# A change to a kernel

A Trainium2 kernel in raw Bass. Each change is traced through the code before it is run; then its result is given, and at the end why.

## The inputs

From the reference program:

~~~python
D_MODEL = 1024
BATCH = 1
SEQ = 256
DEPTH = 2
GRID_W = 64
CTX_LEN = 256
HEAD_DIM = 64
N_SLOTS = D_MODEL // HEAD_DIM
CONV_CH = D_MODEL // 2
CONV_W = 3
NA_HEADS = N_SLOTS // 2
NA_ROWS = 8
NA_COLS = 16
SWA_HEADS = N_SLOTS // 2
SWA_KV_HEADS = max(1, SWA_HEADS // 4)
SWA_WINDOW = 128
BLOCK = 128
DIFF_HEADS = N_SLOTS // 4
D_FF = 256 * math.ceil(8 * D_MODEL / 3 / 256)
N_EXPERTS = 8
TOP_K = 2
D_FF_EXPERT = D_FF // 2
ROPE_THETA = 10000.0
EPS = 1e-6
NEG = -1e30
N_EVEN = (DEPTH + 1) // 2
N_ODD = DEPTH // 2
NA_W = NA_HEADS * HEAD_DIM
EV_Q = 3 * CONV_CH + NA_W
EV_KV = 2 * NA_W
EV_OUT = CONV_CH + NA_W
C_Q = SWA_HEADS * HEAD_DIM
C_KV = SWA_KV_HEADS * HEAD_DIM
D_QK = DIFF_HEADS * 2 * HEAD_DIM
D_V = DIFF_HEADS * 2 * HEAD_DIM
OD_Q = C_Q + D_QK
OD_KV = 2 * C_KV + D_QK + D_V
OD_OUT = C_Q + D_V
NORM_EPS = 1e-6
D_FF_2 = 2816
CONV_CH_2 = 1024
CONV_WIDTH = 31
SSM_D_INNER = 1024
SSM_HEAD_DIM = 64
SSM_HEADS = SSM_D_INNER // SSM_HEAD_DIM
SSM_GROUPS = 2
def setup_inputs(seed=0):
    out = dict(first_inputs(seed))
    for name, value in second_inputs(seed + 1).items():
        if name != "x":
            out[name + "_2"] = value
    return out
def setup_inputs(seed=0):
    import zlib
    import numpy as np
    out = dict(_drawn_inputs(seed))
    spreads = {}
    factors = {'ev_q_g': 8.0,
     'ev_k_g': 8.0,
     'ev_rpb': 8.0,
     'od_cq_g': 8.0,
     'od_ck_g': 8.0,
     'od_sink': 8.0,
     'od_dq_g': 6.592,
     'od_dk_g': 3.808,
     'od_lam_q1': 2.892,
     'od_lam_k2': 4.086,
     'od_subln_g': 3.364,
     'conv_dw_b_2': 2.708,
     'conv_ln_b_2': 5.211,
     'ssm_conv_b_2': 3.173}
    for name, (base, spread) in spreads.items():
        noise = np.random.default_rng([zlib.crc32(name.encode()), seed]).standard_normal(out[name].shape)
        drawn = base * np.exp(spread * noise) if base else spread * noise
        out[name] = jnp.asarray(drawn.astype(out[name].dtype))
    for name, factor in factors.items():
        out[name] = (out[name] * factor).astype(out[name].dtype)
    return out
~~~

## The kernel

This version passes the check below. Parts that the changes do not touch are left out, as marked.

~~~python
from contextlib import ExitStack
import concourse.bass as bass
from concourse import mybir
import numpy as np
F32 = mybir.dt.float32
F32R = mybir.dt.float32r
ACT = mybir.ActivationFunctionType
ALU = mybir.AluOpType
AX = mybir.AxisListType
P = 128
TOK = 256
NT = TOK // P
D = 1024
KD = D // P
N = 512
# ... lines 16 to 19 left out
FF = 2816
# ... lines 21 to 27 left out
    def __init__(self, n=0):
        self.n = n
        self.turn = None
        self.per = 0
    def at(self, ahead=0):
        if self.turn is None:
            return self.n + ahead
        return self.turn * self.per + (self.n + ahead)
def twice(count, ahead):
    if count.turn is None:
        return 2 * count.n + ahead
    return count.turn * (2 * count.per) + (2 * count.n + ahead)
class Turns:
    def __init__(self, turn, times, counts):
        self.times = times
        self.start = [(c, c.n, per) for c, per in counts]
        for c, per in counts:
            c.turn, c.per = turn, per
# ... lines 46 to 50 left out
    def __init__(self, eng, sem, plan, key):
        self.eng, self.sem, self.plan, self.key, self.n = eng, sem, plan, key, 0
    def put(self, ins, name=None):
        ins.then_inc(self.sem, 1)
        self.n += 1
        for each in name if isinstance(name, tuple) else (name,):
            if each:
                self.plan["new"][each] = (self.key, self.n)
        return ins
    def link(self, ins, name=None):
        self.put(ins, name)
        self.eng.wait_ge(self.sem, self.n)
# ... lines 63 to 66 left out
    after = (i[:, None] > i[None, :]) * 1.0
# ... lines 68 to 71 left out
    ctx = np.repeat(pick[:, 1:2], P, 1)
    e = np.arange(EXPERTS)
    before = np.broadcast_to((e[None, :] < e[:, None]).reshape(1, -1) * 1.0, (P, EXPERTS * EXPERTS))
# ... lines 75 to 91 left out
    flat = lambda a: np.ascontiguousarray(np.asarray(a, np.float32).reshape(P, -1))
# ... lines 93 to 97 left out
def program(nc, a, out, plan):
    plan["new"] = {}
    old = plan["old"]
    ctx = ExitStack()
    sems = {}
    def sem(name):
        if name not in sems:
            sems[name] = ctx.enter_context(nc.semaphore(name))
        return sems[name]
    def sb(name, shape, dt=F32):
        return ctx.enter_context(nc.sbuf_tensor(name, shape, dt))
    h = sb("h", [P, NT, D])
    hc = sb("hc", [P, NT, D])
# ... lines 111 to 114 left out
    xhi = sb("xhi", [P, KD, TOK], F32R)
    xlo = sb("xlo", [P, KD, TOK], F32R)
    tmp = sb("tmp", [P, NT, D])
# ... lines 118 to 120 left out
    ident, upto, after = kb[:, 0:P], kb[:, P:2 * P], kb[:, 2 * P:3 * P]
    pick_lat, pick_ctx = kb[:, 3 * P:4 * P], kb[:, 4 * P:5 * P]
    before = kb[:, 5 * P:5 * P + 64]
    pick = kb[:, 5 * P + 64:5 * P + 66]
    from0, from1 = kb[:, 5 * P + 66:5 * P + 66 + TOK], kb[:, 5 * P + 67:5 * P + 67 + TOK]
    cols = sb("cols", [P, 5, P])
    mod = sb("mod", [P, 4, KD, 2])
    scal = sb("scal", [P, 2, KD, 2])
    mod1 = sb("mod1", [P, 4, KD, 2])
    scal1 = sb("scal1", [P, 2, KD, 2])
    ss = sb("ss", [P, 96])
# ... lines 132 to 155 left out
        return got
# ... lines 157 to 163 stand in the diff
    OQ, QK = 1024, 1792
    R_O = region("o", pl=([P, NT, OW], F32), pc=([P, NT, OW - OQ], F32), sq=([P, NT, QK], F32),
# ... lines 166 to 176 left out
    R_M = region("m", hhi=([P, FT, TOK], F32R), hlo=([P, FT, TOK], F32R), xmhi=([P, NT, D], F32R),
# ... lines 178 to 186 left out
    psum = [ctx.enter_context(nc.psum_tensor(f"bank{i}", [P, N], F32)) for i in range(8)]
    G, U, O, T = psum[0:2], psum[2:4], psum[4:6], psum[6:8]
# ... lines 189 to 213 left out
    class Load:
        def __init__(self, eng):
            self.eng, self.r = eng, Count()
        def unit(self, src, kt, n):
            slot = self.r.n % RAWS
            if self.r.n >= RAWS:
                self.eng.wait_ge(sem("w_lo"), twice(self.r, 2 - 2 * RAWS))
# ... lines 221 to 227 left out
        def __init__(self, eng, high):
            self.eng, self.high = eng, high
            self.r = Count()
            self.used = Count()
            self.total = old.get("units", (0, 10 ** 6))[1]
            self.beside, self.steps, self.tiles_out = None, 0, 0
            self.shapes, self.until = {}, None
        def with_(self, beside):
            self.beside, self.steps = beside, 0
# ... lines 237 to 251 left out
                    self.eng.wait_ge(sem("w_used"), twice(self.r, j - 3))
# ... lines 253 to 263 left out
                self.eng.wait_ge(sem("w_used"), twice(self.used, 0))
# ... lines 265 to 273 left out
            work(lambda: self.eng.wait_ge(sem("w_used"), twice(self.used, 0)))
# ... lines 275 to 285 left out
        def __init__(self, eng):
            self.eng, self.r = eng, Count()
            self.needs = {}
            self.tiles_out = 0
        def tile_by_tile(self, xh, xl, k0, kt, n, banks, start, stop, mark=False):
# ... lines 291 to 307 left out
                        ins.then_inc(sem("w_used"), 1)
# ... lines 309 to 335 left out
                ins.then_inc(sem("w_used"), 1)
# ... lines 337 to 345 left out
    PER_PAIR = 4
# ... lines 347 to 350 left out
    def load_ffn(ld, w1, w3, w2, f):
# ... lines 352 to 357 left out
        if f == FF:
            with ld.eng.Fori(1, full) as i:
                turns = Turns(i - 1, full - 1, [(ld.r, PER_PAIR)])
                for w in (w1, w3):
                    for k0 in (0, 4):
                        src = w[k0 * P:(k0 + 4) * P, bass.ds(i * N, N)].rearrange("(k p) n -> p k n", p=P)
# ... lines 364 to 372 left out
    CHUNKS = FF // N + 1
# ... lines 374 to 381 left out
    class Ffn:
        def __init__(self, eng, stream):
            self.eng, self.s = eng, stream
            self.pairs, self.ys = Count(1), Count(1)
            self.raw = False
# ... lines 387 to 391 left out
    class FfnPe(Ffn):
        def turn_over(self, n):
            self.eng.wait_ge(sem("product_ready"), self.pairs.at(0))
            self.eng.wait_ge(sem("turned_lo"), self.pairs.at(-1))
# ... lines 396 to 399 left out
            ins.then_inc(sem("turned"), 1)
        def pair(self, n, former, also=None):
            self.eng.wait_ge(sem("silu_done"), self.pairs.at(0))
# ... lines 403 to 407 left out
            self.s.unit(xhi, xlo, 4, 4, n, G, False, True)
            self.eng.wait_ge(sem("product_ready"), self.pairs.at(0))
            self.eng.wait_ge(sem("y_done"), self.ys.at(0))
# ... lines 411 to 417 stand in the diff
                self.eng.wait_ge(sem("y_done"), self.ys.at(0))
                if c == 1:
                    self.eng.wait_ge(sem("product_ready"), self.pairs.at(0))
                last = len(down_spans(f, c)) - 1
                for n, (k0, kt) in enumerate(down_spans(f, c)):
                    if c == 0:
                        self.eng.wait_ge(sem("turned_lo"), self.pairs.at(0 if k0 + kt > last_tile else -1))
                    if by_tile and c and n == last:
                        self.s.tile_by_tile(hhi, hlo, k0, kt, N, banks, False, True, True)
                        continue
# ... lines 428 to 433 stand in the diff
            def work():
                self.eng.wait_ge(sem("turned"), self.pairs.at(0))
                if not isinstance(tile, int):
                    self.eng.wait_ge(sem("turned"), 1)
# ... lines 438 to 445 left out
        def pair(self, n, former, tile, roots=None):
            def silu():
                self.eng.wait_ge(sem("product_ready"), self.pairs.at(0))
                if roots:
                    roots()
                for t in range(NT):
                    ins = nc.scalar.activation(sg[:, t, 0:n], G[t][:, 0:n], ACT.Silu,
                                               scale=row_root(t) if self.raw else 1.0)
                ins.then_inc(sem("silu_done"), 1)
# ... lines 455 to 459 left out
        def down(self, f, post=None):
            ws = widths(f)
            last = len(spans(f // P)) - 1
            for c, banks in enumerate((O, U)):
                for n, _ in enumerate(spans(f // P)):
                    if post and c and n == last:
                        self.s.last(lambda done: post(c, banks, done))
                        continue
                    self.s.step(self.turned_hi(ws[-1], (len(ws) - 1) * 4) if c == n == 0
                                else (lambda: post(c, banks)) if post and n == last else None)
            self.ys.n += 2
    class FfnDve(Ffn):
        def turned_lo(self, n, tile):
            def work():
                self.eng.wait_ge(sem("turned_hi"), self.pairs.at(0))
                for b in range(0, n, TOK):
# ... lines 476 to 478 left out
                    flat = "p k t -> p (k t)"
# ... lines 480 to 483 left out
        def pair(self, n, former, tile, also=None, roots=None):
            def product():
                self.eng.wait_ge(sem("silu_done"), self.pairs.at(1))
# ... lines 487 to 500 left out
        def down(self, f, post=None):
# ... lines 502 to 506 left out
                        post(c, banks).then_inc(sem("y_done"), 1)
# ... lines 508 to 510 left out
                    ins.then_inc(sem("y_done"), 1)
# ... lines 512 to 515 left out
                            self.eng.sem_inc(sem("y_done"), 1)
# ... lines 517 to 526 left out
    row_root = lambda t: ss[:, 92 + t:93 + t]
# ... lines 528 to 546 left out
        def __init__(self, eng, key):
            self.eng, self.key = eng, key
            self.chain = Chain(eng, sem(f"{key}_done"), plan, key)
            self.put, self.link = self.chain.put, self.chain.link
            self.outs = Count()
        def after(self, *names):
            for name in names:
                if plan["dry"]:
                    continue
                key, n = old[name]
                self.eng.wait_ge(sem(f"{key}_done"), n)
    def blocks(cols_, order):
        return order or range(0, cols_, N)
    def project_load(ld, w, k, cols_, first=0, extra=None, order=None):
        for i, c0 in enumerate(blocks(cols_, order)):
            ld.columns(w, k, first + c0, min(N, cols_ - c0))
            if extra:
                extra(i)
    def project_pe(e, s, xs, cols_, tag, extra=None, order=None, by_tile=False):
# ... lines 566 to 568 left out
                e.eng.wait_ge(sem("out_done"), e.outs.n - 2)
# ... lines 570 to 582 left out
    def project_act(e, s, k, cols_, to, extra=None, post=None, order=None, scale=None, roots=None):
# ... lines 584 to 589 left out
                    e.eng.sem_inc(sem("out_done"), 1)
# ... lines 591 to 596 left out
                ins.then_inc(sem("out_done"), 1)
# ... lines 598 to 600 left out
                    e.eng.sem_inc(sem("out_done"), 1)
# ... lines 602 to 606 left out
    def project_dve(e, s, k, cols_, extra=None, post=None, order=None):
        for i, c in enumerate(blocks(cols_, order)):
            banks = (G, U, O)[e.outs.n % 3]
            for u in range(k // P // 4):
                if post and c + N >= cols_ and u == k // P // 4 - 1:
                    s.last(lambda done: post(1, banks, done))
                    continue
                s.step((lambda: post(c // N, banks)) if post and u == k // P // 4 - 1 else None)
            e.outs.n += 1
            if extra:
                extra(i)
# ... lines 618 to 635 left out
    xf = y[:, :, :].rearrange("p t d -> p (t d)").rearrange("p (k c) -> p k c", k=KD)
# ... lines 637 to 639 left out
        pairs = [G, U, O]
        pairs.pop(e.outs.n % 3)
        return pairs[0] + pairs[1]
    def norm_act(e, src, tag, scale, shift, *deps):
        banks = norm_banks(e, tag[:3] == "in_")
        rms_act(e, src, tag, *deps)
        for k in range(KD):
            if k % 2 == 0:
                e.after(f"{tag}:xT{k // 2}")
            bank = banks[k // 2][:, (k % 2) * TOK:(k % 2) * TOK + TOK]
            bias = shift(k) if shift else 0.0
            e.put(nc.scalar.activation(xf[:, k, :], bank, ACT.Identity, bias=bias, scale=scale(k)),
                  f"{tag}:xf{k}")
    def norm_pool(e, tag):
        roots_pool(e, tag)
    def norm_dve(e, src, tag, to=None):
# ... lines 656 to 668 left out
    def norm_pe(e, tag, *deps):
        banks = norm_banks(e, tag[:3] == "in_")
        e.after(*deps)
        for t in range(NT):
            e.after(f"{tag}:xn{t}")
            for b in range(4):
                for k in range(2):
                    c = k * TOK + t * P
                    kk = 2 * b + k
                    ins = nc.tensor.transpose(banks[b][:, c:c + P], tmp[:, t, kk * P:kk * P + P], ident)
                if t == NT - 1:
                    e.put(ins, f"{tag}:xT{b}")
    def turn_banks(e, tag, posted):
        taken = {None: (), "ffn": (1,), "proj": ((e.outs.n - 1) % 3,)}[posted]
        first = e.outs.n % 3 if tag[:3] == "in_" else 0
# ... lines 684 to 686 left out
        banks = turn_banks(e, tag, posted)
# ... lines 688 to 704 left out
        banks = turn_banks(e, tag, posted)
# ... lines 706 to 725 left out
        banks = turn_banks(e, tag, posted)
# ... lines 727 to 742 left out
    def raw_pool(e, tag):
        for t in range(NT):
            e.after(f"{tag}:ss{t}")
            e.link(nc.gpsimd.tensor_scalar(row_root(t), row_root(t), EPS, None, ALU.add))
            e.link(nc.gpsimd.tensor_tensor(row_root(t), row_root(t), mhalf[:, 0:1], ALU.pow), f"{tag}:root{t}")
    def follow(e, s, tag, pairs=4):
        for b in range(pairs):
            s.needs[2 * b] = lambda b=b: e.after(f"{tag}:x{b}")
    row1, gates1 = R_F["row"], R_F["gates1"]
# ... lines 752 to 767 left out
        part, c0 = c // 2, c * N % D
        to = row1[0:4, c % 2, :] if has_columns(c) else gates1[0:4, part // 3, c0:c0 + N]
        e.put(nc.scalar.activation(to, O[c % 2][0:4, :], ACT.Copy), f"mod1 row{c}")
    def chunk_columns_dve(e, c):
        e.after(f"mod1 cols_ps{c}")
        part, k0 = c // 2, c % 2 * 4
        bias = cols[:, 4, 8 * part + k0:8 * part + k0 + 4].rearrange("p (k o) -> p k o", o=1).broadcast_to([P, 4, 2])
# ... lines 775 to 783 left out
    def dense_mod_pe(e, f, first):
        former = None
        for j, n in enumerate(widths(FF)):
            turn_columns = (lambda c=first + j - 1: chunk_columns_pe(e, c)) \
                if j and has_columns(first + j - 1) else None
            f.pair(n, former, turn_columns)
# ... lines 790 to 796 stand in the diff
            f.pair(n, former, (j - 1) * 4)
            f.s.step()
            f.s.step(lambda: chunk_act(e, first + j))
# ... lines 800 to 812 left out
        for g, part in enumerate((2, 5)):
# ... lines 814 to 826 left out
    def resid_dve(e, hh, tag, outs=None, banks=GATES):
        e.after(tag + ":gate")
        if outs is not None:
            e.eng.wait_ge(sem("out_done"), outs)
# ... lines 831 to 840 left out
    def side_load(e, dst, src, name):
        e.eng.dma_start(dst, src).then_inc(sem("in_" + name), 16)
    def loaded(e, name, n=1):
        e.eng.wait_ge(sem("in_" + name), 16 * n)
# ... lines 845 to 848 left out
        for tile, row, src in prm_src:
# ... lines 850 to 882 left out
    def late(l, st, chunk_, turn_=None):
# ... lines 884 to 901 left out
        for g, part in enumerate((2, 5)):
            side_load(e, gates[4:5, g, :], a["ada_b"][l:l + 1, part * D:part * D + D], f"late{l}")
    def mod_chunk_pe(e, s):
        if e.outs.n >= 3:
            e.eng.wait_ge(sem("out_done"), e.outs.n - 2)
        bank = (G, U, O)[e.outs.n % 3][0]
# ... lines 908 to 915 left out
    def mod_pe(e, s, l, ffn):
        e.after("spad")
        e.eng.wait_ge(sem("y_done"), ffn.ys.n)
        for _ in EARLY:
            mod_chunk_pe(e, s)
        e.eng.wait_ge(sem("out_done"), e.outs.n)
# ... lines 922 to 925 left out
    def late_pe(e, s, l, st):
        def turn_():
            e.eng.wait_ge(sem("out_done"), e.outs.n - 1)
# ... lines 929 to 931 left out
    def mod_chunk_act(e, s, c):
        bank = (G, U, O)[e.outs.n % 3][0]
        part, c0 = c // 2, c * N % D
# ... lines 935 to 937 left out
        def take():
            nc.scalar.activation(to, bank[0:4, :], ACT.Copy).then_inc(sem("out_done"), 1)
# ... lines 940 to 955 left out
        for st in range(2):
            e.link(nc.vector.scalar_tensor_tensor(out=scal[:, i, :, st], in0=mod[:, 2 * i + 1, :, st],
                                                  scalar=1.0, in1=gain, op0=ALU.add, op1=ALU.mult), name)
    def mod_dve(e, s, l):
# ... lines 960 to 970 stand in the diff
            cut_pair(e, name, b)
    prob = [tmp[:, i, 0:N] for i in range(2)]
# ... lines 973 to 1036 left out
    def attn_act(e, base, items, also=None):
# ... lines 1038 to 1049 left out
    p_e, qT, kT, cT = R_E["p"], R_E["qT"], R_E["kT"], R_E["cT"]
# ... lines 1051 to 1058 left out
        for hd in range(NA_H):
# ... lines 1060 to 1069 left out
    EV_ORDER = [c * N for c in (3, 4, 0, 1, 2, 5)]
# ... lines 1071 to 1083 left out
        for hd in range(NA_H):
# ... lines 1085 to 1101 left out
    def even_root_dve(e, st, t):
        c = SS_E[st] + t * 16
        qk = p_e[:, st, t, 1536:2560].rearrange("p (h d) -> p h d", d=HD)
        e.link(nc.vector.tensor_tensor(qk, qk, over(ss[:, c:c + 16], 16, HD), ALU.mult))
    def even_gain_dve(e, st, t):
# ... lines 1107 to 1112 stand in the diff
        if i == 11:
            e.after(f"qk_e{st}:root", "gqk")
        if 11 <= i < 11 + 2 * NT:
            t, stage = (i - 11) // 2, (i - 11) % 2
            (even_root_dve, even_gain_dve)[stage](e, st, t)
    def even_ctx_dve(e, i, outs):
        if i < NT:
            if i == 0:
                e.eng.wait_ge(sem("out_done"), outs)
# ... lines 1122 to 1134 left out
    def odd_zeros_dve(e, st):
# ... lines 1136 to 1141 stand in the diff
            even_squares_act(e, 0, i - 6)
    def even_ctx_act(e, i, outs):
        if i == 4:
            even_q_out(e, 0, T)
        if i == 6:
            e.eng.wait_ge(sem("out_done"), outs + 3)
# ... lines 1148 to 1158 left out
    def turn_pairs(banks, src, at):
        for b in range(4):
            for t in range(NT):
                c = (b % 2) * TOK + t * P
                ins = nc.tensor.transpose(banks[b // 2][:, c:c + P], src(t)[:, at + b * P:at + b * P + P], ident)
        return ins
    def even_ctx_pe(e, i):
# ... lines 1166 to 1178 left out
        if i == 4:
            e.after("convT0", "qk_e:1")
            e.put(turn_pairs(T, rows_(1), 2048), "kT_ps1")
            e.eng.wait_ge(sem("out_done"), e.outs.n - 1)
# ... lines 1183 to 1245 left out
    def heads_out_act(e, tag, first=4, scale=1.0):
# ... lines 1247 to 1251 left out
    pl, pc, sq, gain, qTo, kTo, band, rope, unit_, gcos, gsin = (
        R_O[n] for n in ("pl", "pc", "sq", "gain", "qT", "kT", "band", "rope", "one", "gcos", "gsin"))
    lamv, lame, sink, nsink, sinke, sublng, router, vtop = small.values()
# ... lines 1255 to 1260 stand in the diff
            for t in range(NT):
                half = slice((hd % 2) * HD, (hd % 2) * HD + HD)
# ... lines 1263 to 1270 left out
        for hd in range(4):
# ... lines 1272 to 1279 left out
    def odd_pool(e):
# ... lines 1281 to 1286 left out
            side_load(e, lamv[:, i * HD:i * HD + HD], a[name].broadcast_to([P, HD]), "odd")
# ... lines 1288 to 1293 stand in the diff
        quarters = lambda ap: ap.rearrange("p g (a b c) -> p g a b c", a=2, b=2)
# ... lines 1295 to 1304 left out
    def odd_sums_dve(e, t, heads_, from_, to, dep, name):
        e.after(dep)
        c = to + t * heads_
        e.link(nc.vector.tensor_reduce(ss[:, c:c + heads_], by_head(sq[:, t, from_:from_ + heads_ * HD]), AX.X,
                                       ALU.add), name)
    def odd_products_dve(e, t, parts):
        for hd, n, g in parts:
            part, at = pl[:, t, hd * HD:(hd + n) * HD], hd % 16 * HD
            cos = gcos[:, t, g, :].rearrange("p (o d) -> p o d", o=1).broadcast_to([P, n, HD])
            e.put(nc.vector.tensor_tensor(by_head(cos_part[:, at:at + n * HD]), by_head(part), cos, ALU.mult))
            quad = lambda ap: ap.rearrange("p (h a b c) -> p h a b c", a=2, b=2, c=16)
            sin = gsin[:, t, g, :].rearrange("p (o a b c) -> p o a b c", o=1, a=2, b=2)
            for b in range(2):
                e.put(nc.vector.tensor_tensor(quad(sin_part[:, at:at + n * HD])[:, :, :, b, :],
                                              quad(part)[:, :, :, 1 - b, :],
                                              sin[:, :, :, b, :].broadcast_to([P, n, 2, 16]), ALU.mult))
        e.eng.wait_ge(e.chain.sem, e.chain.n)
    def odd_turn_dve(e, t, hd, n):
        at = hd % 16 * HD
        e.link(nc.vector.tensor_tensor(pl[:, t, hd * HD:(hd + n) * HD], cos_part[:, at:at + n * HD],
                                       sin_part[:, at:at + n * HD], ALU.add))
    def odd_scaled_dve(e, src, t, hd, n, c, name):
        part = by_head(src[:, t, hd * HD:(hd + n) * HD])
        e.link(nc.vector.tensor_tensor(part, part, over(ss[:, c:c + n], n, HD), ALU.mult), name)
    def odd_twins_dve(e, src, t, hd, c, to, name):
        twice_ = lambda ap, w: ap.rearrange("p (h o d) -> p h o d", h=2, o=1).broadcast_to([P, 2, 2, w])
        root = ss[:, c:c + 2].rearrange("p (h o d) -> p h o d", o=1, d=1).broadcast_to([P, 2, 2, HD])
        e.link(nc.vector.tensor_tensor(to[:, t, :].rearrange("p (h o d) -> p h o d", h=2, o=2),
# ... lines 1333 to 1344 stand in the diff
            odd_products_dve(e, 0, Q_PARTS)
        if i == 5:
            for t in range(NT):
                odd_sums_dve(e, t, 16, 0, SS_Q, f"sq_q{t}", "ss_q")
            odd_turn_dve(e, 0, 0, 16)
        if i == 6:
# ... lines 1351 to 1364 stand in the diff
            e.link(nc.scalar.activation(band[:, :, :].rearrange("p t k -> p (t k)"), kTo[:, 0, :], ACT.Copy), "band")
        if i == 4:
            e.eng.wait_ge(sem("out_done"), outs + 2)
# ... lines 1368 to 1376 left out
        if i == 4:
            e.after("ss_c")
# ... lines 1379 to 1398 stand in the diff
            for t in range(NT):
# ... lines 1400 to 1410 left out
    def odd_q_pe(e, i):
        if i < 2:
            e.after("q_o1" if i == 0 else "qoT0")
            for b in range(4):
                for t in range(NT):
                    c, k = (b % 2) * TOK + t * P, (4 * i + b) * P
                    ins = nc.tensor.transpose(T[b // 2][:, c:c + P], pl[:, t, k:k + P], ident)
            e.put(ins, f"qoT_ps{i}")
    def odd_k_pe(e):
        e.eng.wait_ge(sem("out_done"), e.outs.n)
# ... lines 1421 to 1452 left out
    def lambda_dve(e):
        for i in range(2):
            pr = lamv[:, 2 * i * HD:2 * i * HD + HD]
            e.link(nc.vector.tensor_tensor(pr, pr, lamv[:, (2 * i + 1) * HD:(2 * i + 2) * HD], ALU.mult))
            e.link(nc.vector.tensor_reduce(lame[:, i:i + 1], pr, AX.X, ALU.add), "lam dots")
        e.link(nc.vector.tensor_scalar(sublng[:, :], cols[:, 1, 104:105], 1.0 - LAM_INIT, None, ALU.mult), "sublng")
# ... lines 1459 to 1492 left out
    mhi, mlo, xmhi, xmlo, ohi, olo, sel, selT, mask, kept, turn, order, slot_of, weight, share, ids = R_M.values()
# ... lines 1494 to 1522 left out
        at = lambda i: G[0][:, 64 + 8 * i:72 + 8 * i]
# ... lines 1524 to 1581 left out
        for r, banks in enumerate(FIRST_BANKS):
# ... lines 1583 to 1601 left out
        banks = G if i else T
# ... lines 1603 to 1611 left out
    def gather_pe(e, i, r, first=None):
        n = wide(i) * P
        for banks, rows in ((first[0:2], xmhi), (first[2:4], xmlo)) if first else ((G, xmhi), (T, xmlo)):
# ... lines 1615 to 1622 left out
        for r, banks in enumerate(FIRST_BANKS):
# ... lines 1624 to 1631 left out
        for banks, x_ in ((G, xhi), (T, xlo)):
# ... lines 1633 to 1677 left out
            ins.then_inc(sem("turned"), 1)
        e.after("sel0", "rows_lo")
        for r, banks in enumerate(FIRST_BANKS):
# ... lines 1681 to 1685 left out
                e.eng.wait_ge(sem("silu_done"), f.pairs.at(0))
# ... lines 1687 to 1691 left out
                        e.eng.wait_ge(sem("y_done"), f.ys.at(0))
# ... lines 1693 to 1703 left out
                e.eng.wait_ge(sem("y_done"), f.ys.at(0))
# ... lines 1705 to 1710 left out
                e.eng.wait_ge(sem("y_done"), f.ys.at(0))
# ... lines 1712 to 1720 left out
                            e.eng.wait_ge(sem("silu_done"), f.pairs.at(0))
# ... lines 1722 to 1729 left out
        e.eng.wait_ge(sem("y_done"), f.ys.at(0))
# ... lines 1731 to 1742 left out
                e.eng.wait_ge(sem("turned"), f.pairs.at(0))
# ... lines 1744 to 1757 left out
                    ins.then_inc(sem("silu_done"), 1)
# ... lines 1759 to 1797 left out
                    e.eng.wait_ge(sem("silu_done"), f.pairs.at(1))
# ... lines 1799 to 1818 left out
                ins.then_inc(sem("y_done"), 1)
# ... lines 1820 to 1837 left out
        def post(c, banks, done=None):
# ... lines 1839 to 1853 left out
        def post(c, banks, done=None):
# ... lines 1855 to 1872 left out
        part = slice(half * N, half * N + N)
        e.link(nc.vector.scalar_tensor_tensor(out=h[:, t, part], in0=y[:, t, part], scalar=ss[:, t:t + 1],
                                              in1=h[:, t, part], op0=ALU.mult, op1=ALU.add),
               (f"{tag}:h{t}{half}", tag + ":h"))
# ... lines 1877 to 2065 left out
        e.link(nc.scalar.activation(ABS, ABS, ACT.Exp, scale=-1.0))
        e.link(nc.scalar.activation(ABS, ABS, ACT.Ln, bias=onec[:, 0:1]))
# ... lines 2068 to 2167 left out
        e.link(nc.vector.scalar_tensor_tensor(out=DT.rearrange("p t h -> p (t h)"), in0=DT.rearrange("p t h -> p (t h)"),
                                              scalar=0.0, in1=ABS.rearrange("p t h -> p (t h)"),
                                              op0=ALU.max, op1=ALU.add))
# ... lines 2171 to 2287 left out
    def dil_pe(e, i):
        if 1 <= i <= 6:
            r = i - 1
            e.eng.wait_ge(sem("out_done"), e.outs.n - 1)
# ... lines 2292 to 2340 left out
    def merge_dve(e, base):
        merge_low_dve(e, base, 1)
        merge_share_dve(e, base, 1)
        for g in range(3):
            merge_scale_dve(e, 1, g)
            if g:
                merge_add_dve(e, 1, g, tmp[:, 1, 0:N])
    def merge_act(e, t):
# ... lines 2349 to 2354 stand in the diff
    STAGES = plan["stop"]
    def on(n):
        return STAGES >= n
    with ctx:
        block = ctx.enter_context(nc.Block())
        @block.sync
        def _(sp):
            ld = Load(sp)
            mod_load(ld, 0, EARLY)
            for st in range(2):
                project_load(ld, a["ev_w_in"][0], D, 6 * N, extra=late(0, st, lambda c: mod_load(ld, 0, (c,))),
                             order=EV_ORDER)
            for _ in range(2):
                project_load(ld, a["ev_w_out"][0], D, D)
            if on(2):
# ... lines 2370 to 2377 stand in the diff
                    key, n = old["expert ids"]
# ... lines 2379 to 2405 left out
        def _(g):
            e = Engine(g, "pool")
            setup_pool(e)
# ... lines 2409 to 2428 stand in the diff
            if on(5):
                raw_pool(e, "a0")
# ... lines 2431 to 2446 left out
        def _(act):
# ... lines 2448 to 2451 left out
            for name in ("silu_done", "turned_hi"):
# ... lines 2453 to 2462 stand in the diff
            s.with_(None)
            for st in range(2):
                if st:
                    conv_u_act(e, 1, psum[4:6])
                    conv_g_act(e, 1, T)
                attn_act(e, ATT0[st], E_ITEMS[st])
# ... lines 2469 to 2484 stand in the diff
                window_sinks_act(e)
# ... lines 2486 to 2523 left out
        def _(dve):
# ... lines 2525 to 2528 left out
            for name in ("product_ready", "turned_lo", "y_done"):
# ... lines 2530 to 2539 stand in the diff
                if st == 0:
                    mod_columns_dve(e, 1, gain2(0), "late0:cols", "late0")
            e.eng.wait_ge(sem("out_done"), e.outs.n)
            s.with_(None)
            odd_zeros_dve(e, 1)
            for st, src in enumerate((h, hc)):
# ... lines 2546 to 2549 left out
                heads_out_dve(e, f"att_e{st}", 16, ATT0[st], lambda half: slice(half, 7 + half, 2))
                cut_x(e, f"cat_e{st}", range(2, 4), lambda b: f"att_e{st}:oT{b}")
# ... lines 2552 to 2566 stand in the diff
                window_sinks_dve(e, ATT0[2])
                heads_out_dve(e, "att_w", 16, ATT0[2], lambda half: slice(4 * half, 4 * half + 4))
# ... lines 2569 to 2582 left out
            if on(5):
# ... lines 2584 to 2590 left out
                e.eng.wait_ge(sem("out_done"), e.outs.n)
# ... lines 2592 to 2615 left out
        def _(pe):
            e = Engine(pe, "pe")
            s = Use(pe)
            f = FfnPe(pe, s)
            pe.sem_inc(sem("turned"), 1)
# ... lines 2621 to 2633 stand in the diff
                if st:
                    conv_pe(e, 1)
# ... lines 2636 to 2641 left out
                follow(e, s, f"cat_e{st}")
                project_pe(e, s, [(xhi, xlo, KD)], D, f"out_e{st}")
# ... lines 2644 to 2658 stand in the diff
                attn_pe(e, ATT0[3], D_ITEMS, None, "att_w:oT")
                heads_out_pe(e, "att_d")
# ... lines 2661 to 2669 left out
            if on(5):
# ... lines 2671 to 2674 left out
                e.eng.wait_ge(sem("out_done"), e.outs.n)
# ... lines 2676 to 2680 left out
            if on(6):
# ... lines 2682 to 2686 left out
                e.eng.wait_ge(sem("out_done"), e.outs.n)
# ... lines 2688 to 2694 left out
def kernel(**inputs):
# ... lines 2696 to 2699 left out
    rows, width = TOK // 64, 64
# ... lines 2701 to 2719 left out
~~~

## The check

Each version is built for the chip and then run in the instruction-level simulator with its race detector on. The run must end, and the outputs must be finite and agree with the reference within bounds. A version can fail by a data race, a semaphore race, a deadlock, NaN or inf, wrong values, a read of memory that it has not written, or a refusal by the build. The simulator fills memory that was never written with NaN and refuses most reads of bytes that still belong to an earlier tile.

## Change 1, to the kernel above

~~~diff
--- before.py
+++ after.py
@@ -157,7 +157,7 @@
     R_S = region("s", mr=([P, 2 * D], F32), prm=([P, 5, P], F32), srow=([P, P], F32),
                  ssig=([P, 2 * KD], F32))
     R_F = region("f", hhi=([P, FF // P, TOK], F32R), hlo=([P, FF // P, TOK], F32R), row=([P, 2, N], F32),
-                 gates1=([P, 2, D], F32))
+                 gates1=([P, 2, D], F32), xn=([P, NT, D], F32), xe=([P, KD, TOK], F32))
     R_E = region("e", p=([P, 2, NT, 6 * N], F32), qT=([P, 4, 2 * TOK], F32), kT=([P, 4, 2 * TOK], F32),
                  cT=([P, 4, TOK + 2], F32), bias=([P, 2, NT, TOK], F32), gqk=([P, 2 * HD], F32))
     OW = 2304
@@ -411,7 +411,7 @@
             self.s.unit(xhi, xlo, 0, 4, n, U, True, False)
             self.s.unit(xhi, xlo, 4, 4, n, U, False, True)
             self.pairs.n += 1
-        def down(self, f, by_tile=False):
+        def down(self, f, by_tile=False, also=None):
             ws = widths(f)
             last_tile = (len(ws) - 1) * 4
             for c, banks in enumerate((O, U)):
@@ -428,6 +428,8 @@
                     self.s.unit(hhi, hlo, k0, kt, N, banks, n == 0, n == last)
                     if c == 0 and n == 0:
                         self.turn_over(ws[-1])
+                    if also:
+                        also(c, n)
             self.ys.n += 2
     class FfnAct(Ffn):
         def turned_hi(self, n, tile):
@@ -790,7 +792,7 @@
             chunk_pe(e, f.s, first + j)
             former = n
         e.after(f"mod1 row{first + CHUNKS - 1}")
-        f.down(FF)
+        f.down(FF, also=lambda c, n: inside_ffn_pe(e, f, (FF1, IN_O0)[first // CHUNKS], c, n))
     def dense_mod_act(e, f, first):
         former = None
         for j, n in enumerate(widths(FF)):
@@ -960,11 +962,41 @@
         for _ in EARLY:
             mod_chunk_dve(e, s)
         mod_columns_dve(e, 0, gain1(l), f"mod{l}:cols", f"mod{l}")
-    def cut_pair(e, name, b):
+    def cut_pair(e, name, b, of=None):
+        of = xf if of is None else of
         flat = lambda ap: ap[:, 2 * b:2 * b + 2, :].rearrange("p k t -> p (k t)")
-        e.link(nc.vector.tensor_copy(flat(xhi), flat(xf)))
-        e.put(nc.vector.tensor_tensor(flat(xlo), flat(xf), flat(xhi).bitcast(F32), ALU.subtract),
+        e.link(nc.vector.tensor_copy(flat(xhi), flat(of)))
+        e.put(nc.vector.tensor_tensor(flat(xlo), flat(of), flat(xhi).bitcast(F32), ALU.subtract),
               (f"{name}:x{b}", f"{name}:x"))
+    class Early:
+        def __init__(self, tag, of, rows, turned, banks, scale, shift):
+            self.tag, self.of, self.rows, self.turned = tag, of, rows, turned
+            self.banks, self.scale, self.shift = banks, scale, shift
+        def squares_act(self, e, t):
+            e.put(nc.scalar.activation(self.rows(t), self.of[:, t, :], ACT.Square, scale=D ** -0.5,
+                                       accum_out=row_root(t)), f"{self.tag}:ss{t}")
+        def scaled_dve(self, e, t):
+            e.after(f"{self.tag}:root{t}")
+            e.put(nc.vector.tensor_scalar(self.rows(t), self.of[:, t, :], row_root(t), None, ALU.mult),
+                  f"{self.tag}:xn{t}")
+        def turn_pe(self, e, r):
+            e.after(f"{self.tag}:xe0" if r else f"{self.tag}:xn1")
+            e.put(turn_pairs(self.banks, self.rows, r * N), f"{self.tag}:xT{r}")
+        def out_act(self, e, r):
+            e.after(f"{self.tag}:xT{r}")
+            for k in range(4):
+                kk = 4 * r + k
+                e.put(nc.scalar.activation(self.turned[:, kk, :], self.banks[k // 2][:, k % 2 * TOK:k % 2 * TOK + TOK],
+                                           ACT.Identity, bias=self.shift(kk), scale=self.scale(kk)),
+                      f"{self.tag}:xe{r}")
+        def cut_dve(self, e, s, r):
+            e.after(f"{self.tag}:xe{r}")
+            e.eng.wait_ge(sem("w_used"), twice(s.used, 0))
+            for b in (2 * r, 2 * r + 1):
+                cut_pair(e, self.tag, b, self.turned)
+    def modulated(i, st, layer):
+        scal_, mod_ = (scal1, mod1) if layer else (scal, mod)
+        return lambda k: scal_[:, i, k, st:st + 1], lambda k: mod_[:, 2 * i, k, st:st + 1]
     def cut_x(e, name, pairs, dep):
         for b in pairs:
             e.after(dep(b))
@@ -1107,6 +1139,13 @@
         both = p_e[:, st, t, 1536:2560].rearrange("p (a h d) -> p a h d", a=2, d=HD)
         g = R_E["gqk"][:, :].rearrange("p (a o d) -> p a o d", a=2, o=1).broadcast_to([P, 2, 8, HD])
         e.link(nc.vector.tensor_tensor(both, both, g, ALU.mult), f"qk_e:{st}")
+    def even_lat_dve(e, s, i):
+        even_heads_dve(e, 0, i)
+        if i == 4:
+            for t in range(NT):
+                IN_E1.scaled_dve(e, t)
+        if i in (18, 19):
+            IN_E1.cut_dve(e, s, i - 18)
     def even_heads_dve(e, st, i):
         if i in (7, 8):
             even_sums_dve(e, st, i - 7)
@@ -1136,6 +1175,12 @@
         e.after(f"qT_ps{st}")
         e.link(nc.vector.memset(p_e[0:HD, st, :, 1536:2048], 0.0), f"odd zeros{st}")
     def even_lat_act(e, i, outs):
+        if i in (1, 2):
+            if i == 1:
+                loaded(e, "ctx")
+            IN_E1.squares_act(e, i - 1)
+        if i in (8, 12):
+            IN_E1.out_act(e, i // 12)
         if i in (6, 7):
             if i == 6:
                 e.eng.wait_ge(sem("out_done"), outs + 3)
@@ -1255,6 +1300,7 @@
     SS_Q, SS_L, SS_C = 2, 34, 58
     cos_part, sin_part = (flat_rows.rearrange("p k t -> p (k t)") for flat_rows in (kTo[:, 1:3, :], kTo[:, 3:5, :]))
     twin_lat, twin_ctx = sq[:, :, OQ:OQ + 4 * HD], sq[:, :, OQ + 4 * HD:OQ + 8 * HD]
+    OD_ORDER = ([c * N for c in (0, 1, 4, 2, 3)], None)
     def window_items():
         items = []
         for hd in range(8):
@@ -1288,6 +1334,7 @@
         side_load(e, sink[:, :], a["od_sink"].broadcast_to([P, 8]), "odd")
         side_load(e, router[:, :].rearrange("p (k e) -> p k e", e=EXPERTS),
                   a["moe_router"][0].rearrange("(k p) e -> p k e", p=P), "odd")
+        raw_pool(e, "in_o1")
         loaded(e, "odd", 12)
         e.link(nc.gpsimd.tensor_scalar(gain[:, 0:2, :], gain[:, 0:2, :], HD ** -0.5, None, ALU.mult))
         e.link(nc.gpsimd.tensor_scalar(nsink[:, :], sink[:, :], -1.0, None, ALU.mult), "odd loads")
@@ -1333,12 +1380,21 @@
                                        twice_(src[:, t, hd * HD:(hd + 2) * HD], HD), root, ALU.mult), name)
     Q_PARTS, K_PARTS = ((0, 8, 0), (8, 8, 1)), ((16, 2, 2), (20, 8, 3))
     def odd_q_act(e, i, outs):
-        if i in (4, 8):
-            e.eng.wait_ge(sem("out_done"), outs + i // 2)
-            for t in range(NT):
-                part = slice(0, OQ) if i == 4 else slice(OQ, QK)
-                e.put(nc.scalar.activation(sq[:, t, part], pl[:, t, part], ACT.Square), f"sq_{'qk'[i == 8]}{t}")
-    def odd_q_dve(e, i, outs):
+        if i in (1, 2):
+            e.after(f"res_f1:h{i - 1}")
+            IN_O1.squares_act(e, i - 1)
+        if i in (6, 8):
+            IN_O1.out_act(e, i // 8)
+        if i == 4:
+            e.eng.wait_ge(sem("out_done"), outs + 2)
+            for t in range(NT):
+                e.put(nc.scalar.activation(sq[:, t, 0:OQ], pl[:, t, 0:OQ], ACT.Square), f"sq_q{t}")
+    def odd_q_dve(e, s, i, outs):
+        if i == 3:
+            for t in range(NT):
+                IN_O1.scaled_dve(e, t)
+        if i in (8, 9):
+            IN_O1.cut_dve(e, s, i - 8)
         if i == 4:
             e.after("odd tables")
             e.eng.wait_ge(sem("out_done"), outs + 2)
@@ -1351,14 +1407,11 @@
             odd_products_dve(e, 1, Q_PARTS)
         if i == 7:
             odd_turn_dve(e, 1, 0, 16)
-        if i in (8, 9):
-            t = i - 8
-            e.after("q_o:root")
-            odd_scaled_dve(e, pl, t, 0, 16, SS_Q + 16 * t, f"q_o{t}")
-        if i == 9:
-            for t in range(NT):
-                odd_sums_dve(e, t, 12, OQ, SS_L, f"sq_k{t}", "ss_l")
     def odd_k_act(e, i, outs):
+        if i == 0:
+            e.eng.wait_ge(sem("out_done"), outs)
+            for t in range(NT):
+                e.put(nc.scalar.activation(sq[:, t, OQ:QK], pl[:, t, OQ:QK], ACT.Square), f"sq_k{t}")
         if i == 1:
             e.after("odd loads")
             e.put(nc.scalar.activation(unit_[:, :], ident, ACT.Copy))
@@ -1379,20 +1432,25 @@
             e.put(nc.scalar.activation(ss[:, SS_C:SS_C + 24], ss[:, SS_C:SS_C + 24], ACT.Sqrt, scale=1.0 / HD,
                                        bias=epsc[:, 0:1]), "std_c")
     def odd_k_dve(e, i, outs):
-        if i in (0, 1):
-            if i == 0:
-                e.eng.wait_ge(sem("out_done"), outs - 1)
-            odd_products_dve(e, i, K_PARTS)
+        if i == 0:
+            e.after("q_o:root")
+            for t in range(NT):
+                odd_scaled_dve(e, pl, t, 0, 16, SS_Q + 16 * t, f"q_o{t}")
+        if i == 1:
+            for t in range(NT):
+                odd_sums_dve(e, t, 12, OQ, SS_L, f"sq_k{t}", "ss_l")
+        if i in (1, 2):
+            odd_products_dve(e, i - 1, K_PARTS)
             for hd, n, _ in K_PARTS:
-                odd_turn_dve(e, i, hd, n)
-        if i in (2, 3):
-            t = i - 2
+                odd_turn_dve(e, i - 1, hd, n)
+        if i == 2:
+            lambda_dve(e)
+        if i == 3:
             e.after("k_o:root")
-            c = SS_L + 12 * t
-            odd_twins_dve(e, pl, t, 16, c, twin_lat, None)
-            odd_scaled_dve(e, pl, t, 20, 8, c + 4, "k_lat")
-        if i == 3:
-            lambda_dve(e)
+            for t in range(NT):
+                c = SS_L + 12 * t
+                odd_twins_dve(e, pl, t, 16, c, twin_lat, None)
+                odd_scaled_dve(e, pl, t, 20, 8, c + 4, "k_lat")
         if i == 4:
             for t in range(NT):
                 odd_sums_dve(e, t, 12, 0, SS_C, f"sq_c{t}", "ss_c")
@@ -2349,6 +2407,32 @@
         e.after(f"merge low{t}")
         e.link(nc.scalar.activation(negm[:, 24 * t:24 * t + 24], negm[:, 24 * t:24 * t + 24], ACT.Exp),
                f"weight exps{t}")
+    p_ctx = [p_e[:, 1, t, 0:2 * D] for t in range(NT)]
+    halves_of = lambda ap: lambda t: ap[:, t * D:t * D + D]
+    IN_E1 = Early("in_e1", hc, halves_of(p_ctx[0]), p_ctx[1].rearrange("p (k t) -> p k t", k=KD), T, *modulated(0, 1, 0))
+    FF1 = Early("ff1", hc, lambda t: R_F["xn"][:, t, :], R_F["xe"], G, *modulated(1, 1, 0))
+    IN_O0 = Early("in_o0", h, lambda t: R_F["xn"][:, t, :], R_F["xe"], G, *modulated(0, 0, 1))
+    IN_O1 = Early("in_o1", hc, lambda t: tmp[:, t, :], xf, T, *modulated(0, 1, 1))
+    MIXED = CHUNKS * (PER_PAIR + 2)
+    def inside_ffn_act(e, x, dep, i):
+        if i in (2, 3):
+            e.after(dep)
+            x.squares_act(e, i - 2)
+        if i in (MIXED + 3, MIXED + 5):
+            if i == MIXED + 3 and x is IN_O0:
+                e.after("mod1")
+            x.out_act(e, (i - MIXED) // 4)
+    def inside_ffn_dve(e, s, x, i):
+        if i == 5:
+            for t in range(NT):
+                x.scaled_dve(e, t)
+        if i in (MIXED + 7, MIXED + 8):
+            x.cut_dve(e, s, i - MIXED - 7)
+    def inside_ffn_pe(e, f, x, c, n):
+        if c == 0 and n in (2, 4):
+            if n == 2:
+                e.eng.wait_ge(sem("silu_done"), f.pairs.at(0))
+            x.turn_pe(e, n // 4)
     E_ITEMS = [even_items(0), even_items(1)]
     W_ITEMS, D_ITEMS, A_ITEMS = window_items(), diff_items(), dilated_items()
     ATT0 = [0, 16, 32, 48, 64]
@@ -2370,8 +2454,8 @@
                 for st in range(2):
                     load_ffn_mod(ld, a["ffn_w1"][0], a["ffn_w3"][0], a["ffn_w2"][0], st * CHUNKS)
             if on(3):
-                for n, first in ((OW, 0), (OW - OQ, OQ)):
-                    project_load(ld, a["od_w_in"][0], D, n, first)
+                for (n, first), order in zip(((OW, 0), (OW - OQ, OQ)), OD_ORDER):
+                    project_load(ld, a["od_w_in"][0], D, n, first, order=order)
                 project_load(ld, a["od_w_out"][0], D, D)
             if on(4):
                 if not plan["dry"]:
@@ -2409,20 +2493,19 @@
             mod_pool(e, 0)
             norm_pool(e, "in_e0")
             late_pool(e, 0, "in_e0")
+            raw_pool(e, "in_e1")
             even_gains_pool(e)
-            norm_pool(e, "in_e1")
             even_pool(e)
             if on(2):
                 norm_pool(e, "ff0")
                 gates1_pool(e, "ff0:x")
-                norm_pool(e, "ff1")
+                raw_pool(e, "ff1")
+                raw_pool(e, "in_o0")
             if on(3):
                 gates1_copy_pool(e)
-                norm_pool(e, "in_o0")
                 odd_pool(e)
                 root_pool(e, "q_o", SS_Q, SS_Q + 32, HD, "ss_q")
                 root_pool(e, "k_o", SS_L, SS_L + 24, HD, "ss_l")
-                norm_pool(e, "in_o1")
                 root_pool(e, "subln", 0, 8, P, "subln:ss")
             if on(4):
                 norm_pool(e, "moe")
@@ -2453,10 +2536,10 @@
                 act.sem_inc(sem(name), 1)
             s.first()
             mod_act(e, s, 0)
-            for st, src in enumerate((h, hc)):
-                loaded(e, ("x", "ctx")[st])
-                norm_act(e, src, f"in_e{st}", lambda k: scal[:, 0, k, st:st + 1],
-                         lambda k: mod[:, 0, k, st:st + 1], ("mod0", "late0:cols")[st])
+            for st in range(2):
+                if st == 0:
+                    loaded(e, "x")
+                    norm_act(e, h, "in_e0", *modulated(0, 0, 0), "mod0")
                 s.with_(lambda i, outs=e.outs.n: (even_lat_act, even_ctx_act)[st](e, i, outs))
                 project_act(e, s, D, 6 * N, lambda t, c, n: p_e[:, st, t, c:c + n],
                             late(0, st, lambda c: mod_chunk_act(e, s, c)), order=EV_ORDER)
@@ -2469,16 +2552,17 @@
                 heads_out_act(e, f"att_e{st}")
                 project_act(e, s, D, D, lambda t, c, n: y[:, t, c:c + n])
             if on(2):
-                for st, src in enumerate((h, hc)):
-                    norm_act(e, src, f"ff{st}", lambda k: scal[:, 1, k, st:st + 1],
-                             lambda k: mod[:, 2, k, st:st + 1], f"res_e{st}:h")
+                norm_act(e, h, "ff0", *modulated(1, 0, 0), "res_e0:h")
+                for st in range(2):
+                    s.with_(lambda i: inside_ffn_act(e, (FF1, IN_O0)[st], ("res_e1:h", "res_f0:h")[st], i))
                     dense_mod_act(e, f, st * CHUNKS)
+                s.with_(None)
             if on(3):
-                for st, (src, dst, n) in enumerate(((h, pl, OW), (hc, pc, OW - OQ))):
-                    norm_act(e, src, f"in_o{st}", lambda k: scal1[:, 0, k, st:st + 1],
-                             lambda k: mod1[:, 0, k, st:st + 1], "mod1", f"res_f{st}:h")
+                act.sem_inc(sem("out_done"), 2)
+                e.outs.n += 2
+                for st, (dst, n) in enumerate(((pl, OW), (pc, OW - OQ))):
                     s.with_(lambda i, outs=e.outs.n: (odd_q_act, odd_k_act)[st](e, i, outs))
-                    project_act(e, s, D, n, lambda t, c, w: dst[:, t, c:c + w])
+                    project_act(e, s, D, n, lambda t, c, w: dst[:, t, c:c + w], order=OD_ORDER[st])
                 s.with_(None)
                 odd_k_out(e)
                 attn_act(e, ATT0[2], W_ITEMS)
@@ -2530,10 +2614,10 @@
                 dve.sem_inc(sem(name), 1)
             s.first()
             mod_dve(e, s, 0)
-            for st, src in enumerate((h, hc)):
-                norm_dve(e, src, f"in_e{st}")
+            for st in range(2):
                 if st == 0:
-                    s.with_(lambda i: even_heads_dve(e, 0, i))
+                    norm_dve(e, h, "in_e0")
+                    s.with_(lambda i: even_lat_dve(e, s, i))
                 else:
                     s.with_(lambda i, outs=e.outs.n: even_ctx_dve(e, i, outs))
                 project_dve(e, s, D, 6 * N, late(0, st, lambda c: mod_chunk_dve(e, s)), order=EV_ORDER)
@@ -2552,15 +2636,17 @@
                 project_dve(e, s, D, D)
                 resid_dve(e, src, f"res_e{st}", e.outs.n)
             if on(2):
+                norm_dve(e, h, "ff0")
                 for st, src in enumerate((h, hc)):
-                    norm_dve(e, src, f"ff{st}")
+                    s.with_(lambda i: inside_ffn_dve(e, s, (FF1, IN_O0)[st], i))
                     dense_mod_dve(e, f, st * CHUNKS)
+                    s.with_(None)
                     resid_dve(e, src, f"res_f{st}")
             if on(3):
-                for st, (src, n) in enumerate(((h, OW), (hc, OW - OQ))):
-                    norm_dve(e, src, f"in_o{st}")
-                    s.with_(lambda i, outs=e.outs.n: (odd_q_dve, odd_k_dve)[st](e, i, outs))
-                    project_dve(e, s, D, n)
+                e.outs.n += 2
+                for st, n in enumerate((OW, OW - OQ)):
+                    s.with_(lambda i, outs=e.outs.n: odd_k_dve(e, i, outs) if st else odd_q_dve(e, s, i, outs))
+                    project_dve(e, s, D, n, order=OD_ORDER[st])
                 s.with_(None)
                 odd_k_take(e)
                 attn_dve(e, ATT0[2], W_ITEMS, lambda i: nsink[:, i // NT:i // NT + 1])
@@ -2621,13 +2707,18 @@
             setup_pe(e)
             mod_pe(e, s, 0, f)
             for st in range(2):
-                norm_pe(e, f"in_e{st}")
+                if st == 0:
+                    norm_pe(e, "in_e0")
                 follow(e, s, f"in_e{st}")
                 chunks = late_pe(e, s, 0, st)
                 def also(i):
+                    if st == 0 and i == 4:
+                        e.after("in_e1:xe1")
                     chunks(i)
                     if st:
                         even_ctx_pe(e, i)
+                    elif i in (1, 2):
+                        IN_E1.turn_pe(e, i - 1)
                 project_pe(e, s, [(xhi, xlo, KD)], 6 * N, f"in_e{st}", also, EV_ORDER)
             e.eng.wait_ge(sem("out_done"), e.outs.n)
             for st in range(2):
@@ -2644,15 +2735,24 @@
                 resid_pe(e, f"res_e{st}", (pick_lat, pick_ctx)[st], 0)
             if on(2):
                 for st in range(2):
-                    norm_pe(e, f"ff{st}")
+                    if st == 0:
+                        norm_pe(e, "ff0")
                     follow(e, s, f"ff{st}")
                     dense_mod_pe(e, f, st * CHUNKS)
                     resid_pe(e, f"res_f{st}", (pick_lat, pick_ctx)[st], 1)
             if on(3):
+                e.outs.n += 2
+                e.after("in_o0:xe1")
                 for st, n in enumerate((OW, OW - OQ)):
-                    norm_pe(e, f"in_o{st}")
                     follow(e, s, f"in_o{st}")
-                    project_pe(e, s, [(xhi, xlo, KD)], n, f"in_o{st}", (lambda i: odd_q_pe(e, i)) if st else None)
+                    def also(i):
+                        if st:
+                            odd_q_pe(e, i)
+                        elif i == 0:
+                            pe.wait_ge(sem("y_done"), f.ys.n)
+                        elif i in (2, 3):
+                            IN_O1.turn_pe(e, i - 2)
+                    project_pe(e, s, [(xhi, xlo, KD)], n, f"in_o{st}", also, OD_ORDER[st])
                 odd_k_pe(e)
                 attn_pe(e, ATT0[2], W_ITEMS, None, "ckT", "dkT", "dkT0", "qoT1", "band")
                 heads_out_pe(e, "att_w")
~~~

### Trace

1. Hunks in order.
- R_F gains `xn` and `xe`, 8192 B each per partition.
- `FfnPe.down` and `dense_mod_pe` call `also(c, n)` after each unit.
- `cut_pair` takes a source. `Early` does squares (Act), scale (DVE), transpose (PE), modulation (Act) and cut (DVE), using `row_root` in `ss[:, 92:94]`.
- Even latent callbacks carry IN_E1, with rows in `p_e[:, 1]` and banks T.
- `OD_ORDER` reorders five blocks. `odd_pool` gets `raw_pool(e, "in_o1")`. K squares, Q scaling and K products move into the second odd projection.
- FF1 and IN_O0 use banks G inside the FFNs; IN_O1 uses `tmp`, `xf` and T.
- The Pool order changes, four norm blocks go, and `out_done` and `outs.n` gain 2.

2. Space. R_F: hhi and hlo 22 x 256 x 4 = 22528 B each, row 4096, gates1 8192, xn 8192, xe 8192, together 73728 B. R_E: p 49152, qT 8192, kT 8192, cT 4128, bias 4096, gqk 512, together 74272 B. If the regions share a base, as their use in turn suggests, R_F stays below R_E. The placement code is left out.

3. IN_E1 storage. Rows take `p_e[:, 1, 0, 0:2048]` and the turned copy takes `p_e[:, 1, 1, 0:2048]`, viewed as 8 x 256. Act first writes context p at block columns 1536, after PE has used the new xhi. That xhi comes from `cut_dve`, which reads the turned copy, and PE read the rows earlier. The chain orders both overwrites.

4. Does Act have the modulation for stream 1? The old dependency was `late0:cols`; now only `mod0` stands before. `mod_columns_dve(e, 0, ...)` fills `scal[:, i, :, st]` in `for st in range(2)`, so index 0 of both streams belongs to `mod0`, which Act awaited in `norm_act`.

5. Cut positions. Odd Q has five blocks of two units, i = 0..9, and the cuts are at 8 and 9. At i = 8 pairs 0 and 1 of xhi are overwritten, exactly what unit 8 reads. Is unit 8 finished? `cut_dve` waits `w_used` for `twice(s.used, 0)`. That is enough if the callback runs after `used` counts unit i. The body of `step` is left out. `s.first()` suggests weights primed ahead, and the printed `last` uses the same wait before reading finished banks. Even: 12 projection units plus four late chunks of two gives 20, so 18 and 19 are again the last two. Both agree with a count that includes i.

6. FFN positions. MIXED = 6 x (4 + 2) = 36. PE turns after down units n = 2 and 4, indices 38 and 40. Act evacuates at 39 and 41, DVE cuts at 43 and 44. The second turn waits `xe0`, issued by Act at 39, which needs the first turn. No cycle appears. Neither do PE's down units read xhi, so the cut harms nothing.

7. Bank G in down. `turn_pe` is preceded by `silu_done` at `pairs.at(0)`, so the last silu has read G. For FF1, the next FFN writes G with only `ff1:x0` named, which does not name `xe1`. Its weights, however, are cut by Act after step 41 in Act's FIFO, so PE's weight waits cover the read. For IN_O0 the line `e.after("in_o0:xe1")` covers it explicitly.

8. Removed `norm_pe(in_e1)` also made PE follow DVE's `late0`. Could `even_ctx_pe(0)` reuse T too soon? It comes after block 0's two units. A wait in the lines left out likely replaces the lost order. In the other direction, the late turn is guarded by `e.after("in_e1:xe1")` at i == 4.

9. Bank rotation for odd. `outs`: 4 early, 6 + 4, 6 + 4, then 2 + 2 is 28; adding 2 gives 30, and 30 % 3 = 0 selects G. Block 0 uses G, free after xe1. Then `pe.wait_ge(sem("y_done"), f.ys.n)` precedes block 1 in U and block 2 in O, the banks of the FFN result. All three counts add 2. Block 0 waits 28, met long before; block 3 waits 31, a real evacuation of G. The `sem_inc` on Act can run ahead of engine work, but no older `out_done` increment is still open. Which banks GATES names is left out.

10. Shared root columns. The new uses are in_e1, ff1, in_o0 and in_o1. Each new square waits a residual on DVE (`res_e1:h`, `res_f0:h`, `res_f1:h`), and DVE issued the previous `scaled_dve` before it. Pool keeps the same order, and `raw_pool` waits `ss{t}` then releases `root{t}`. All four sources produce that name.

11. IN_O1. Squares wait `res_f1:h`, which also frees y (xf) and tmp. Turns follow blocks 2 and 3, units 5 and 7; Act reads at 6 and 8; DVE cuts at 8 and 9. T was last read by earlier DVE work or freed before `xn1`. The second turn waits `xe0`, available.

12. Odd reorder. Order 0, 1, 4, 2, 3 gives Q columns 0..1023 by unit 3, as `outs + 2` at i = 4 requires. Block 4 has width 256 in `project_load`, `project_pe` and `project_act`, since each takes `min(N, cols_ - c0)` from the order. K squares wait `outs` with all five blocks done. DVE products now lack an own `out_done` wait, but `odd_sums_dve` waits `sq_k0` and `sq_k1` first in the same i == 1 branch, behind Act's wait. Q scaling at i = 0 gives `q_o1` before PE needs it after block 0.

13. Pool order. `odd_pool` can now be reached earlier. R_O puts gain at 18432 + 10240 + 14336 = 43008 B, inside hlo if bases agree. The opening lines of `odd_pool` are left out. In the old Pool path Act's in_o0 squares named `mod1` and `res_f0:h`. The race needs a missing or moved guard that no printed line shows. `raw_pool("in_o1")` follows the side loads and waits on nothing that needs the tables at i = 4: squares are at 1 and 2.

14. `e.after("mod1")` at Act step 39 would lock if DVE made `mod1` only after down. The last column chunk is 9, since 10 and 11 are gate parts, so it can be made in the pair loop; its producer is left out.

15. Weighing. No printed line gives a certain fault. The riskiest access is the IN_O1 cut into xhi during the last Q block, closed by `e.eng.wait_ge(sem("w_used"), twice(s.used, 0))`. The unseen guard in `odd_pool` and the place of `mod1` remain as a race and a deadlock risk. The forecast is a pass.

Verdict before the run: it passes the check (chance of passing: 72 in 100).

### Result

The version passed the check. It also gave the right result on a Trainium2 chip.

## Why change 1 passed

A near version failed with a data race:

~~~text
PsumBankConflict: PSUM bank conflict (core 0): DVE READ(bank2) and the earlier PE WRITE(bank2) both use PSUM bank 2, partitions 0-31, and nothing orders them: the earlier instruction is PE instruction #3412 and engine DVE is only synchronized with PE instructions through #3396.
Prior Instruction I-14917 :  PE Matmult out=[dt.float32@bank2_set:[[512, 128], [1, 512]]] in=[dt.float32r@wlo1_set:[[1024, 128], [1, 512]], dt.float32r@xhi_set+512:[[2048, 128], [1, 128]]] start_tensor_calc=False stop_tensor_calc=False tile_size=(128, 128) tile_position=(0, 0) 
[cut]
~~~

From that version to this one:

~~~diff
--- before.py
+++ after.py
@@ -2559,4 +2559,6 @@
                 s.with_(None)
             if on(3):
+                act.sem_inc(sem("out_done"), 2)
+                e.outs.n += 2
                 for st, (dst, n) in enumerate(((pl, OW), (pc, OW - OQ))):
                     s.with_(lambda i, outs=e.outs.n: (odd_q_act, odd_k_act)[st](e, i, outs))
@@ -2642,4 +2644,5 @@
                     resid_dve(e, src, f"res_f{st}")
             if on(3):
+                e.outs.n += 2
                 for st, n in enumerate((OW, OW - OQ)):
                     s.with_(lambda i, outs=e.outs.n: odd_k_dve(e, i, outs) if st else odd_q_dve(e, s, i, outs))
@@ -2739,9 +2742,16 @@
                     resid_pe(e, f"res_f{st}", (pick_lat, pick_ctx)[st], 1)
             if on(3):
+                e.outs.n += 2
+                e.after("in_o0:xe1")
                 for st, n in enumerate((OW, OW - OQ)):
                     follow(e, s, f"in_o{st}")
-                    project_pe(e, s, [(xhi, xlo, KD)], n, f"in_o{st}",
-                               lambda i: odd_q_pe(e, i) if st else IN_O1.turn_pe(e, i - 2) if i in (2, 3) else None,
-                               OD_ORDER[st])
+                    def also(i):
+                        if st:
+                            odd_q_pe(e, i)
+                        elif i == 0:
+                            pe.wait_ge(sem("y_done"), f.ys.n)
+                        elif i in (2, 3):
+                            IN_O1.turn_pe(e, i - 2)
+                    project_pe(e, s, [(xhi, xlo, KD)], n, f"in_o{st}", also, OD_ORDER[st])
                 odd_k_pe(e)
                 attn_pe(e, ATT0[2], W_ITEMS, None, "ckT", "dkT", "dkT0", "qoT1", "band")
~~~

The easiest place to break is the start of the first odd projection. The removed `norm_pe(e, f"in_o{st}")` had kept PE behind the FFN result, because its transposes needed rows normalized after the FFNs. Now `in_o0` is prepared inside the second FFN, so PE can start while DVE still reads a pair of the `down` banks, here U.

Recounted, `outs.n` stands at 4 + 10 + 10 + 4 = 28, and 28 % 3 = 1 selects U, banks 2 and 3. The near version has no `e.outs.n += 2` and no `y_done` wait. Its message shows a PE matmul from `xhi` into bank 2 and a DVE read of bank 2, with DVE synchronized only through PE #3396 while the write is #3412. The read is likely DVE's copy of the second FFN's result out of U, which the message does not name.

Here 30 % 3 = 0 selects G, which `e.after("in_o0:xe1")` frees. `pe.wait_ge(sem("y_done"), f.ys.n)` then stands before blocks 1 and 2 write U and O. The `act.sem_inc(sem("out_done"), 2)` keeps the counts level.

The deciding rule is that two engines using one PSUM bank and quadrant must be ordered. The message reports a breach of it and the Trainium skill's PSUM page states it. The near version on a chip: not run.

The trace in hindsight. The forecast was right. Step 9 decided it: 28 + 2 = 30 selects G, and `y_done` precedes U and O. Recounts of 73728, 74272, 36 and 43008 bytes or steps hold. Step 1 is false in saying that the K products move into the second odd projection: `odd_k_dve` already ran them there at i = 0 and 1, and the change only shifts them to i = 1 and 2. Step 10 is false in "Each new square waits a residual on DVE": three of four do, while `IN_E1.squares_act` follows `loaded(e, "ctx")`. Steps 5 and 7 leaned on unseen weight and `step` code, step 8 on lines left out, step 11 on a guess about the last reader of T. Step 13's bare remark on the old Pool path omits that Act's `in_o0` norm came after both FFNs in its queue. The pass and the right chip result settle the `mod1` deadlock doubt for the build that ran; for the `odd_pool` overlap the simulator found no race, though its guard is unprinted.

To carry over. When a normalization between two phases is moved earlier and its PE block removed, compute which rotating PSUM bank the next phase writes first, and find the wait that puts the former phase's last reader before each reused bank.
